# A change to a kernel

A Trainium2 kernel in raw Bass. Each change is traced through the code before it is run; then its result is given, and at the end why.

## The inputs

From the reference program:

~~~python
D_MODEL = 2048
BATCH = 1
SEQ = 256
DEPTH = 1
POOL_WIDTH = D_MODEL // 2
POOL_WINDOWS = (2, 4, 8, 16)
POOL_GROUPS = len(POOL_WINDOWS)
POOL_GROUP_DIM = POOL_WIDTH // POOL_GROUPS
SB_HEAD_DIM = 128
SB_HEADS = (D_MODEL // 2) // SB_HEAD_DIM
SB_WIDTH = SB_HEADS * SB_HEAD_DIM
N_BRANCHES = 2
IN_WIDTH = POOL_WIDTH + 3 * SB_WIDTH + N_BRANCHES * D_MODEL
D_FF = 4 * D_MODEL
Q_BLOCK = 128
N_MOD = 6
EPS = 1e-6
ATTN_WIDTH = D_MODEL // 2
ATTN_HEAD_DIM = 128
ATTN_HEADS = ATTN_WIDTH // ATTN_HEAD_DIM
DILATED_BRANCHES = ((128, 1), (512, 4), (2048, 16))
ROPE_THETA = 500000.0
ROPE_DIM = ATTN_HEAD_DIM // 4
HG_WIDTH = D_MODEL - ATTN_WIDTH
HG_EXPAND = 128
HG_HEADS = HG_WIDTH // HG_EXPAND
HG_CHUNK = 64
MIX_WIDTH = ATTN_WIDTH + HG_WIDTH
IN_COLS = 3 * ATTN_WIDTH + 4 * HG_WIDTH
D_FF_2 = 4 * D_MODEL
_drawn_inputs = setup_inputs
def setup_inputs(seed=0):
    out = dict(first_inputs(seed))
    for name, value in second_inputs(seed + 1).items():
        if name != "x":
            out[name + "_2"] = value
    return out
def setup_inputs(seed=0):
    import zlib
    import numpy as np
    out = dict(_drawn_inputs(seed))
    spreads = {}
    factors = {'norm1_w': 5.295,
     'q_norm_w': 8.0,
     'k_norm_w': 8.0,
     'pool_scale': 3.775,
     'norm1_w_2': 4.807,
     'q_norm_w_2': 8.0,
     'k_norm_w_2': 8.0,
     'attn_out_norm_w_2': 36.458,
     'hg_lb_logits_2': 8.0,
     'hg_norm_w_2': 8.0,
     'norm2_w_2': 11.031,
     'norm2_w': 3.852}
    for name, (base, spread) in spreads.items():
        noise = np.random.default_rng([zlib.crc32(name.encode()), seed]).standard_normal(out[name].shape)
        drawn = base * np.exp(spread * noise) if base else spread * noise
        out[name] = __import__('jax').numpy.asarray(drawn.astype(out[name].dtype))
    for name, factor in factors.items():
        out[name] = (out[name] * factor).astype(out[name].dtype)
    return out
~~~

## The kernel

This version passes the check below. Parts that the changes do not touch are left out, as marked.

~~~python
import math
from contextlib import ExitStack
import numpy as np
import concourse.bass as bass
from concourse import mybir
F32 = mybir.dt.float32
F32R = mybir.dt.float32r
I32 = mybir.dt.int32
ALU = mybir.AluOpType
ACT = mybir.ActivationFunctionType
AX = mybir.AxisListType.X
D = 2048
S = 256
KT = D // 128
# ... lines 15 to 18 left out
INV_SQRT = float(1.0 / np.sqrt(128.0))
# ... lines 20 to 27 left out
DIL0 = 541
ANG0 = 479
GM0 = 544
PIECES = ([(n, 0, 2) for n in range(12)]
          + [(n, 0, 4) for n in range(12, 16)] + [(0, 2, 4), (1, 2, 4)]
# ... lines 33 to 38 stand in the diff
    i = np.arange(128)
    s, t = i[:, None], i[None, :]
    sq = {
        "ident": (s == t),
        "lt": (s < t),
        "neglt": np.where(s < t, 0.0, -BIG),
        "nge": -(s >= t).astype(np.float32),
        "nones": -np.ones((128, 128)),
        "ones": np.ones((128, 128)),
# ... lines 48 to 77 left out
    c_f = np.broadcast_to(freq.astype(np.float32)[None, :], (128, 16))
    out = {"sq": c_sq, "st": c_st, "pool": c_pool, "tm": c_t, "lm": c_l, "cc": c_c, "cn": c_n, "freq": c_f}
    return {k: np.ascontiguousarray(v, dtype=np.float32) for k, v in out.items()}
def two_pi_parts(scale):
    left = [math.pi * 2 * scale]
    parts = []
    rest = 2 * math.pi
    for bits in (9, 9, 9):
# ... lines 86 to 88 left out
        parts.append(v * scale)
# ... lines 90 to 94 left out
def heads(ap):
    return ap.rearrange("p (h d) -> p h d", d=128)
# ... lines 97 to 105 left out
def weight_plan(I):
# ... lines 107 to 114 left out
    def spread(part, groups, a, b, gap=12):
        todo = [c for g in groups for c in g + [None] * gap][:-gap]
        n, mixed, done = b - a, list(part[:a]), 0
        for i, item in enumerate(part[a:b]):
# ... lines 119 to 136 left out
    quarter = [[("s", (q, t), v[:, t, 0:2, q * 512:(q + 1) * 512]) for t in range(16)] for q in range(4)]
# ... lines 138 to 162 left out
        self.slot, self.land, self.before = [0] * n, [0] * n, [None] * n
# ... lines 164 to 208 left out
    out, at = [], 0
# ... lines 210 to 242 left out
class Blocks:
    def __init__(self):
        self.all = block_table()
        self.starts = {b[2]: q for q, b in enumerate(self.all)}
        self.by_end, self.bank, self.ev, self.prev, self.at = {}, [], [], [], {}
        self.sum_of, self.head = [], []
        counts, owner, pair, parts = {"act": 0, "dve": 0}, [[None, None] for _ in range(4)], 0, {}
        for q, (name, n, at, ticks) in enumerate(self.all):
# ... lines 251 to 295 left out
def program(nc, I, C, out):
# ... lines 297 to 299 left out
    with ExitStack() as ctx:
        def sb(name, shape, dt=F32, stack=ctx):
            return stack.enter_context(nc.sbuf_tensor(name, shape, dt))
        def sem(name):
            return ctx.enter_context(nc.semaphore(name))
        PS = ctx.enter_context(nc.psum_tensor("PS", [128, 8, 512], F32))
# ... lines 306 to 311 left out
        ACC = sb("ACC", [128, D])
        G = sb("G", [128, D])
        SQ = sb("SQ", [128, 2 * 128])
        VC = sb("VC", [128, 112])
        BC = sb("BC", [128, 192])
        CS = sb("CS", [128, 64])
        MOD = sb("MOD", [128, 8, KT])
        SM = sb("SM", [128, 160])
        SS = sb("SS", [128, 13])
        NT = sb("NT", [128, 3, 32])
        ident, ones = SQ[:, 0:128], SQ[:, 128:256]
# ... lines 323 to 334 left out
        TMP = sb("TMP", [128, 2, 512], F32, phase)
# ... lines 336 to 397 left out
        E2 = TMP[:, :, :].rearrange("p t n -> p (t n)")[:, 0:768].rearrange("p (b x) -> p b x", b=2)
# ... lines 399 to 412 left out
        R2 = SM[:, 128:160].rearrange("p (b x) -> p b x", b=4)
        MS2 = SM[:, 8:40].rearrange("p (a t h) -> p a t h", a=2, t=2)
        RS2 = SM[:, 40:72].rearrange("p (a t h) -> p a t h", a=2, t=2)
        OS = SM[:, 72:88].rearrange("p (t h) -> p t h", t=2)
        OR = SM[:, 88:104].rearrange("p (t h) -> p t h", t=2)
# ... lines 418 to 436 left out
        at, vcol = 0, {}
        vectors = [("norm1_w", 16), ("norm2_w", 16), ("norm1_w_2", 16), ("norm2_w_2", 16), ("pool_scale", 8),
                   ("attn_out_norm_w_2", 8), ("q_norm_w", 1), ("k_norm_w", 1), ("hg_norm_w_2", 1)]
        for name, n in vectors:
            vcol[name] = at
            at += n
        nvec = at
        def vc(name, t=0):
            return VC[:, vcol[name] + t:vcol[name] + t + 1]
        s_raw = [sem(f"raw{i}_landed") for i in range(6)]
        s_c, s_sq, s_vec, s_x, s_pw = sem("c_landed"), sem("sq_landed"), sem("vec_landed"), sem("x_landed"), sem("pw_landed")
        s_gb, s_b2, s_cc, s_out = sem("gbias_landed"), sem("b2_landed"), sem("cc_landed"), sem("out_stored")
        s_cl, s_lg, s_pos = sem("cl_landed"), sem("logits_landed"), sem("pos_landed")
# ... lines 450 to 456 stand in the diff
        s_n1, s_dg, s_xnT, s_xT, s_hx, s_ah, s_al = (sem("norm1_cols"), sem("norm1_diagonals"), sem("norm1_turned"), sem("norm1_xT"),
                                                     sem("norm1_mod"), sem("a_hi"), sem("a_lo"))
        s_poolA, s_poolT, s_poolB, s_bh, s_bl = (sem("pool_mixed"), sem("pool_copied"), sem("pool_mapped"), sem("b_hi"),
                                                 sem("b_lo"))
        s_qsq, s_msr, s_rs, s_qkn = sem("qk_squares"), sem("qk_sums"), sem("rsqrt_step"), sem("qk_normed")
        s_stT, s_stq, s_stZ, s_stx, s_ste, s_stE, s_st3, s_stO = [sem("stick_" + x) for x in (
            "turned", "qk", "z", "softplus", "masked", "e", "a", "o")]
        s_str, s_sth, s_stl = sem("stick_constants"), sem("stick_hi"), sem("stick_lo")
        s_mg, s_mT, s_mh, s_ml = sem("merged"), sem("m_turned"), sem("m_hi"), sem("m_lo")
        s_x1, s_ssq = sem("x_added"), sem("x_squares")
        s_nd, s_nsq, s_ndg, s_nR, s_nT, s_nv, s_nh, s_nl = [sem("norm_" + x) for x in (
            "cols", "sqrt", "diagonals", "rows", "turned", "scaled", "hi", "lo")]
        s_half = sem("first_half_done")
        s_fc, s_fr, s_fs, s_fl, s_fp = sem("f_low_part"), sem("f_relu"), sem("f_square"), sem("f_lo"), sem("f_gated")
        s_ct, s_lb, s_lbe, s_gs, s_f, s_ln = (sem("ct_rounded"), sem("lb_difference"), sem("lb_made"), sem("gate_sigmoid"),
                                              sem("forget"), sem("log_forget"))
        s_lfh, s_lfl, s_hm, s_he, s_hq, s_hp, s_hv, s_hk, s_hc, s_ho, s_oo = [sem("hg_" + x) for x in (
            "lf_hi", "lf_lo", "cums", "decays", "scaled", "pairs", "summed", "k7", "carry", "o", "o_copied")]
        s_an, s_trig, s_rsq, s_rms, s_rpn, s_rp = [sem("rope_" + x) for x in ("angle", "trig", "squares", "sums", "normed", "turned")]
        s_dT, s_dq, s_dZ, s_dm, s_dx, s_dp, s_dW, s_dc, s_dO, s_do = [sem("dil_" + x) for x in (
            "turned", "qk", "scores", "max", "exp", "weighted", "p_turned", "p_copied", "o", "o_scaled")]
        s_osq, s_osr, s_on, s_hs, s_hT, s_hh, s_hl = [sem("mix_" + x) for x in (
            "squares", "sums", "normed", "gated", "turned", "hi", "lo")]
        s_asq, s_att, s_aT, s_ath, s_atl = [sem("attn_" + x) for x in ("squares", "scaled", "turned", "hi", "lo")]
        s_ccr = sem("cc_rounded")
# ... lines 482 to 488 stand in the diff
            if not by_pe:
                reduced[b, g] = 8 * len(reduced)
            for n in range(4):
                fin.setdefault(tick + (n if by_pe else 4 + (3 * n + 1) // 2), []).append((b, g, n))
            if g in (2, 5):
                gates[b, g] = 4 * len(gates)
            else:
                diags[b, g] = 8 * len(diags)
                mods += 2 if g in (1, 4) else 1
                cols[b, g] = mods
# ... lines 499 to 503 left out
            return {"wo": 0, "ff2": 8, "ob": 16, "fg2": 24}[name] + 2 * n + t + 1
        block = ctx.enter_context(nc.Block())
        @block.sync
        def _(e):
# ... lines 508 to 514 stand in the diff
                    e.wait_ge(s_ev[eng], count)
                    e.dma_start(X[:, :, :], I["x"][0].rearrange("(t p) d -> p t d", p=128)).then_inc(s_x, 16)
                if st.before[i]:
                    what, count = st.before[i]
                    e.wait_ge(s_lo if what == "lo" else s_ada, count)
# ... lines 520 to 526 left out
        def _(e):
            def mm(o, l, r, start, stop):
                return e.matmul(o, l, r, start=start, stop=stop, skip_group_check=True)
            def turn(o, i):
                return e.transpose(o, i, ident)
# ... lines 532 to 536 left out
            def chunk(j, q, c, last, hi, lo, k0, norm=None):
                e.wait_ge(s_lo, j + 1)
                b = bl.bank[q]
                for kk in range(2):
                    k = k0 + 2 * c + kk
# ... lines 542 to 544 left out
                    for t in range(2):
                        if c + kk == 0:
                            bank_free(q, t)
                        o, ts = PS[:, b + t, :], slice(t * 128, t * 128 + 128)
                        mm(o, hi[:, k, ts], h, c + kk == 0, False)
                        mm(o, hi[:, k, ts], l, False, False)
                        m = mm(o, lo[:, k, ts], h, False, last and kk == 1)
                m.then_inc(s_wdone, 1)
            def chunk_end(j, q, c, hi, lo, k0):
                e.wait_ge(s_lo, j + 1)
                for t in range(2):
                    o, ts = PS[:, bl.bank[q] + t, :], slice(t * 128, t * 128 + 128)
                    for kk in range(2):
                        k = k0 + 2 * c + kk
                        h, l = wh(j)[:, kk * 512:(kk + 1) * 512], wl(j)[:, kk * 512:(kk + 1) * 512]
                        mm(o, hi[:, k, ts], h, False, False)
                        mm(o, hi[:, k, ts], l, False, False)
                        m = mm(o, lo[:, k, ts], h, False, kk == 1)
                    m.then_inc(s_wdone if t else s_half, 1)
            def chunk_t(j, q, c, both, norm=None):
                e.wait_ge(s_lo, j + 1)
                b = bl.bank[q]
                for kk in range(2):
# ... lines 568 to 570 left out
                    for i in range(4):
                        cols = slice(kk * 512 + i * 128, kk * 512 + (i + 1) * 128)
# ... lines 573 to 578 left out
            e.wait_ge(s_sq, 16)
            e.wait_ge(s_vec, 16 * (len(vectors) + 2))
            e.transpose(PS[:, 4, 0:nvec], stage[0:nvec, 0, :], ident[0:nvec, 0:nvec])
            e.transpose(PS[:, 4, 128:224], stage[0:96, 1, :], ident[0:96, 0:96])
            e.transpose(PS[:, 4, 256:352], stage[0:96, 2, :], ident[0:96, 0:96]).then_inc(s_vecT, 1)
            for i in range(8):
                b = 4 + i % 3
                if i == 0:
                    e.wait_ge(s_vc, 3)
                    e.wait_ge(s_x, 16)
                    e.wait_ge(s_dg, 2)
                if i > 2:
                    e.wait_ge(s_xT, i - 2)
                for k in (2 * i, 2 * i + 1):
                    for t in range(2):
                        at = (k % 2) * 256 + t * 128
                        m = mm(PS[:, b, at:at + 128], X[:, t, k * 128:(k + 1) * 128], TMP[:, t, 0:128], k % 2 + t == 0, True)
                m.then_inc(s_xnT, 1)
            def quarter(q):
# ... lines 598 to 607 stand in the diff
                    e.wait_ge(s_g, gates[1, 2] + n)
                else:
                    e.wait_ge(s_atl, 8)
                mm(PS[:, 7, :], ones, ACC[:, n * 512:(n + 1) * 512], True, True).then_inc(s_sum, 1)
            def pool_mix(g):
# ... lines 613 to 701 left out
            def root_rows(at):
                inst, _, rs = norms[at][:3]
                e.wait_ge(s_ndg, 3 * inst + 2)
                mm(PS[:, 0, 0:256], ones, rs[:, 0, :], True, True).then_inc(s_nR, 1)
            def hgrn(i, s):
# ... lines 707 to 732 left out
                elif s in (4, 5):
                    part = s - 4
# ... lines 735 to 859 left out
            for j in range(AUP):
# ... lines 861 to 865 left out
                for kk in range(2):
# ... lines 867 to 869 left out
                    for t in range(2):
                        if begins and kk == 0:
                            bank_free(q, t)
                        o, ts = PS[:, b + t, :], slice(t * 128, t * 128 + 128)
# ... lines 874 to 926 left out
        def _(e):
            def af(o, i, f, **kw):
                return e.activation(o, i, f, **kw)
            done = [0]
            def feed(upto):
                while done[0] < min(upto + 1, NW):
# ... lines 933 to 940 left out
                    af(wh(j), raw_at(i), ACT.Copy).then_inc(s_hi, 1)
                    done[0] += 1
            def sqrt_of_norm(count):
                e.wait_ge(s_nd, count)
                return af(SS[:, 10:12], SS[:, 10:12], ACT.Sqrt)
            def preload_sqrt():
                af(SS[:, 12:13], ident[:, 0:1], ACT.Sqrt)
            e.wait_ge(s_c, 32)
            af(CS[:, 0:32], CS[:, 32:64], ACT.Sigmoid).then_inc(s_cs, 1)
            e.wait_ge(s_x, 16)
            for t in range(2):
# ... lines 952 to 964 stand in the diff
            def evac(q, t):
                name, n, at, ticks = bl.all[q]
                ps = PS[:, bl.bank[q] + t, :]
                done_at = at + ticks
                if name in ("in1", "part"):
                    dst = in1_home(n, t)
                    if bl.ev[q][t][0] == "act":
                        e.wait_ge(s_wdone, done_at)
                        af(dst, ps, ACT.Copy).then_inc(s_ev["act"], 1)
                    elif name == "in1" and 2 <= n < 6:
# ... lines 975 to 977 left out
                        af(TMP[:, t, :], dst, ACT.Square).then_inc(s_qsq, 1)
# ... lines 979 to 982 left out
                elif name in ("ff1", "fg1"):
# ... lines 984 to 988 left out
                    af(mem["rl"][:, t, :].rearrange("p (a s) -> p a s", s=256), two, ACT.Copy).then_inc(s_fc, 1)
                elif name in ("ff2", "fg2") and n < 4:
                    mem = M1 if name == "ff2" else M2
                    e.wait_ge(s_wdone, done_at)
                    af(mem["acc"][:, t, n * 512:(n + 1) * 512], ps, ACT.Copy).then_inc(s_ev["act"], 1)
                elif name == "in2":
                    n = IN2_ORDER[n]
                    which, half = n // 2, n % 2
                    cols = slice(half * 512, (half + 1) * 512)
                    e.wait_ge(s_wdone, done_at)
                    if which < 3:
                        if n == 0 and t == 0:
                            e.wait_ge(s_f, 16)
                        af(QK[:, which, t, cols], ps, ACT.Copy).then_inc(s_ev["act"], 1)
                    elif which == 5:
                        af(HG[:, 1, t, cols], ps, ACT.Copy).then_inc(s_ev["act"], 1)
# ... lines 1005 to 1010 left out
                elif name == "oa":
# ... lines 1012 to 1014 left out
                    af(HG[:, 1 + n // 2, t, (n % 2) * 512:(n % 2) * 512 + 512], ps, ACT.Copy).then_inc(s_ev["act"], 1)
# ... lines 1016 to 1027 left out
            def squares(name, n, t):
# ... lines 1029 to 1036 left out
                af(dump, X[:, t, n * 512:(n + 1) * 512], ACT.Square, accum_out=SS[:, at:at + 1]).then_inc(s_ssq, 1)
# ... lines 1038 to 1043 left out
            def norm_tile(at, i):
                inst, mod, _, hn, hi, _ = norms[at]
                b_col = MOD[:, 4 * (mod // 2) + 2 * (mod % 2) + 1, :]
                for k in (2 * i, 2 * i + 1):
                    e.wait_ge(s_nv, 16 * inst + k + 1)
                    af(hi[:, k, :], hn[:, k % 4, :], ACT.Identity, bias=b_col[:, k:k + 1]).then_inc(s_nh, 1)
            def norm_begin(at):
# ... lines 1051 to 1054 left out
                af(SS[:, 10:12], SS[:, 10:12], ACT.Sqrt).then_inc(s_nsq, 1)
                e.wait_ge(s_mod, cols[mod // 2, 4 if mod % 2 else 1])
# ... lines 1057 to 1063 left out
            def pool_copy(g):
                e.wait_ge(s_poolA, g + 1)
                af(PT[:, 2 * g:2 * g + 2, :].rearrange("p a b -> p (a b)"), PS[:, 4, :], ACT.Copy).then_inc(s_poolT, 1)
            def pool_split(g):
                e.wait_ge(s_poolB, g + 1)
                for c in range(2):
# ... lines 1070 to 1072 left out
                    af(BH[:, k, :], PS[:, 5, c * 256:c * 256 + 256], ACT.Copy, scale=vc("pool_scale", k)).then_inc(s_bh, 1)
            def stick(h, s):
                b = h % 2
                qk, e1, e3 = QKT[:, b, :], E1[:, b, :], E3[:, b, :]
                if s == 0:
# ... lines 1078 to 1080 left out
                    if h == 0:
                        e.wait_ge(s_vc, 4)
                        e.wait_ge(s_stat, 16)
                        af(STR[:, :], ST[:, 128:512], ACT.Copy)
                        af(IR[:, :], ident, ACT.Copy).then_inc(s_str, 1)
                    if h > 1:
                        e.wait_ge(s_stE, h - 1)
                    af(qk[:, 0:256], PS[:, 4, 0:256], ACT.Copy, scale=SM[:, 0:1]).then_inc(s_stq, 1)
                    af(qk[:, 256:512], PS[:, 4, 256:512], ACT.Copy, scale=vc("k_norm_w")).then_inc(s_stq, 1)
                elif s == 2:
# ... lines 1091 to 1095 left out
                    af(e1, e1, ACT.Exp, scale=-1.0).then_inc(s_stx, 1)
                    e.wait_ge(s_stx, 3 * h + 2)
                    af(e1, e1, ACT.Ln, bias=1.0).then_inc(s_stx, 1)
# ... lines 1099 to 1101 left out
                elif s == 7:
                    e.wait_ge(s_stO, h + 1)
                    af(BH[:, 8 + h, :], PS[:, 7, 0:256], ACT.Copy).then_inc(s_bh, 1)
            def mixed(k):
                e.wait_ge(s_mT, k + 1)
                af(AH[:, k, :], PS[:, 4 + k % 4, 0:256], ACT.Copy).then_inc(s_mh, 1)
            def hgrn(i, s):
                h, t = i // 2, i % 2
                hs = slice(h * 128, (h + 1) * 128)
                if s == 0:
# ... lines 1112 to 1114 left out
                    af(LFH[:, :], HK[:, 1, t, hs], ACT.Copy).then_inc(s_lfh, 1)
                elif s == 1:
# ... lines 1117 to 1125 left out
                    af(XT[:, :], PS[:, 7, 0:256], ACT.Copy).then_inc(s_he, 1)
                elif s == 5 and t == 1:
# ... lines 1128 to 1130 left out
                    af(A2[:, 128:256], PS[:, 7, 256:384], ACT.Copy).then_inc(s_hc, 1)
                elif s == 7:
                    e.wait_ge(s_ho, i + 1)
                    af(HG[:, 0, t, hs], PS[:, 7, 384:512], ACT.Copy).then_inc(s_oo, 1)
# ... lines 1135 to 1146 left out
            def dilated(h, s):
# ... lines 1148 to 1150 left out
                if s == 0:
# ... lines 1152 to 1157 left out
                    af(QT2[:, b, :], PS[:, 4, :], ACT.Copy).then_inc(s_dq, 1)
                elif s == 3:
# ... lines 1160 to 1162 left out
                    af(p[:, 0:128], PS[:, 5, 0:128], ACT.Exp, bias=rr[:, 2:3], scale=INV_SQRT).then_inc(s_dx, 1)
                    af(p[:, 128:384], PS[:, 5, 128:384], ACT.Exp, bias=rr[:, 3:4], scale=INV_SQRT).then_inc(s_dx, 1)
                elif s == 6:
# ... lines 1166 to 1168 left out
                    af(pt, PS[:, 6, 0:384], ACT.Copy).then_inc(s_dc, 1)
                elif s == 8:
                    e.wait_ge(s_dO, h + 1)
                    e.wait_ge(s_dp, 4 * h + 4)
                    af(QK[:, 0, 0, hs], PS[:, 7, 0:128], ACT.Copy, scale=rr[:, 6:7]).then_inc(s_do, 1)
                    af(QK[:, 0, 1, hs], PS[:, 7, 128:256], ACT.Copy, scale=rr[:, 7:8]).then_inc(s_do, 1)
# ... lines 1175 to 1182 left out
            def mix_split(k):
                e.wait_ge(s_hT, k + 1)
                af(MHI[:, k, :], PS[:, 4 + 2 * (k % 2), 0:256], ACT.Copy, scale=vc("hg_norm_w_2")).then_inc(s_hh, 1)
            def attn_squares(t):
# ... lines 1187 to 1191 left out
                af(MP[:, :], QK[:, 0, t, :], ACT.Square, accum_out=SM[:, 124 + t:125 + t]).then_inc(s_asq, 1)
            def attn_scale():
                e.wait_ge(s_rs, RSQ["attn"])
                for t in range(2):
                    af(QK[:, 0, t, :], QK[:, 0, t, :], ACT.Copy, scale=SM[:, 126 + t:127 + t]).then_inc(s_att, 1)
            def attn_split(k):
                e.wait_ge(s_aT, k + 1)
                af(AH[:, k, :], PS[:, 4 + k % 4, 0:256], ACT.Copy, scale=vc("attn_out_norm_w_2", k)).then_inc(s_ath, 1)
            def side(j):
# ... lines 1201 to 1220 left out
                if j == IN2 + 4:
                    e.wait_ge(s_b2, 32)
                    af(CT[:, 0:1024], EX[:, :], ACT.Copy).then_inc(s_ct, 1)
                if j == IN2 + 5:
                    af(CT[:, 1024:1152], QP[:, 0:128], ACT.Copy).then_inc(s_ct, 1)
                if j == IN2 + 8:
                    e.wait_ge(s_lb, 1)
                    for i in range(2):
                        af(LB[:, i, :], QK[:, 1, 0, :], ACT.Sigmoid, scale=(1.0, -1.0)[i]).then_inc(s_lbe, 1)
# ... lines 1230 to 1239 left out
                if j == DIL0:
                    e.wait_ge(s_cc, 32)
                    af(CNR[:, :], CCN[:, 384:768], ACT.Copy)
                    af(IR2[:, :], ident, ACT.Copy).then_inc(s_ccr, 1)
# ... lines 1244 to 1260 left out
                if j == OA + 7:
                    attn_scale()
                if OA + 8 <= p < OA + 12:
                    attn_split(2 * (p - OA - 8))
                    attn_split(2 * (p - OA - 8) + 1)
# ... lines 1266 to 1272 stand in the diff
                        ff_square(q, t)
                if side_first(j):
                    side(j)
                for q, t in bl.ended(j):
# ... lines 1277 to 1283 stand in the diff
                if not side_first(j):
                    side(j)
        @block.vector
        def _(e):
            def tt(o, a, b, op):
                return e.tensor_tensor(o, a, b, op)
            def ts(o, a, s1, s2, op0, op1):
                if s2 is None:
                    return e.tensor_scalar(o, a, s1, None, op0)
                return e.tensor_scalar(o, a, s1, s2, op0, op1)
            def stt(o, a, s, b, op0, op1):
                return e.scalar_tensor_tensor(out=o, in0=a, scalar=s, in1=b, op0=op0, op1=op1)
            def red(o, i, op):
                return e.tensor_reduce(o, i, AX, op)
            done = [0]
            def item(i):
                kind, info, _ = st.items[i]
                if kind == "w":
                    j = st.j[i]
                    e.wait_ge(s_hi, j + 1)
                    tt(wl(j), raw_at(i), f32(wh(j)), ALU.subtract).then_inc(s_lo, 1)
                    return
                e.wait_ge(s_raw[st.slot[i]], st.land[i])
                if kind == "s":
                    q, t = info
                    acc = ACC[:, 1024 * (q % 2):1024 * (q % 2) + 1024]
                    if t == 0:
                        if q == 0:
                            e.wait_ge(s_cs, 2)
                        o = ts(acc, raw_at(i), CS[:, 0:1], None, ALU.mult, None)
                    else:
                        e.wait_ge(s_ada, st.ada[i] - 1)
                        o = stt(acc, raw_at(i), CS[:, t:t + 1], acc, ALU.mult, ALU.add)
                    o.then_inc(s_ada, 1)
                    return
                blk, g, t, h = info
                acc = ACC[:, h * 1024:(h + 1) * 1024]
                col = CS[:, 16 * blk + t:16 * blk + t + 1]
                if t == 0:
                    at = order.index((blk, g))
                    if h == 0 and at > 0:
                        before = order[at - 1]
                        if before in gates:
                            e.wait_ge(s_g, gates[before] + 4)
                        else:
                            e.wait_ge(s_diag, diags[before] + 8)
                    o = ts(acc, raw_at(i), col, None, ALU.mult, None)
                else:
                    e.wait_ge(s_ada, st.ada[i] - 2)
                    o = stt(acc, raw_at(i), col, acc, ALU.mult, ALU.add)
                o.then_inc(s_ada, 1)
            def feed(upto):
                while done[0] < len(st.items) and st.j[done[0]] <= upto:
# ... lines 1337 to 1355 stand in the diff
                    e.wait_ge(s_ah, k + 1)
                    tt(AL[:, k, :], xT[:, k, :], f32(AH[:, k, :]), ALU.subtract).then_inc(s_al, 1)
# ... lines 1358 to 1364 stand in the diff
                    part = ACC[:, cols_n]
                if g in (2, 5):
                    if n == 0:
                        if (b, g) == (0, 2):
                            e.wait_ge(s_gb0, 16)
                        else:
                            e.wait_ge(s_gb, 4 * gates[b, g])
                    tt(G[:, cols_n], part, G[:, cols_n], ALU.add).then_inc(s_g, 1)
                    return
                dst = MOD[:, 4 * b + {0: 1, 1: 0, 3: 3, 4: 2}[g], :]
                tt(heads(part), heads(part), ident.unsqueeze(1).broadcast_to([128, 4, 128]), ALU.mult).then_inc(s_diag, 1)
                e.wait_ge(s_diag, diags[b, g] + 2 * n + 1)
                red(dst[:, 4 * n:4 * n + 4], heads(part), ALU.add).then_inc(s_diag, 1)
# ... lines 1378 to 1380 left out
                tt(dst, dst, BC[:, 96 * b + 16 * g:96 * b + 16 * g + 16], ALU.add).then_inc(s_mod, 1)
                if g in (1, 4):
                    nw = vcol[("norm1_w" if g == 1 else "norm2_w") + ("" if b == 0 else "_2")]
                    e.wait_ge(s_mod, cols[b, g] - 1)
                    stt(dst, dst, 1.0, VC[:, nw:nw + 16], ALU.add, ALU.mult).then_inc(s_mod, 1)
            def add_x(name, n, t, ps, tmp, ev):
                c = slice(n * 512, (n + 1) * 512)
                tt(tmp, ps, G[:, c], ALU.mult).then_inc(s_ev["dve"], 1)
                e.wait_ge(s_ev["dve"], ev)
                tt(X[:, t, c], X[:, t, c], tmp, ALU.add).then_inc(s_x1, 1)
            def evac(q, t):
# ... lines 1392 to 1394 left out
                c = slice(n % 4 * 512, n % 4 * 512 + 512)
                if name in ("in1", "part"):
                    if bl.ev[q][t][0] == "dve":
                        part = dst = in1_home(n, t)
# ... lines 1399 to 1405 left out
                        tt(dst, ps, part, ALU.add).then_inc(s_ev["dve"], 1)
# ... lines 1407 to 1411 left out
                elif name == "bup":
# ... lines 1413 to 1417 left out
                    tt(SG[:, t, c], SG[:, t, c], SB[:, t, c], ALU.add).then_inc(s_mg, 1)
# ... lines 1419 to 1429 left out
                elif name in ("ff1", "fg1"):
# ... lines 1431 to 1434 left out
                    tt(low, two, low, ALU.add).then_inc(s_ev["dve"], 1)
                elif name in ("ff2", "fg2") and n >= 4:
# ... lines 1437 to 1446 left out
                    if n < 28:
                        tt(acc, ps, acc, ALU.add).then_inc(s_ev["dve"], 1)
                        if n >= 24:
# ... lines 1450 to 1455 left out
                            tt(X[:, t, c], X[:, t, c], acc, ALU.add).then_inc(s_fp, 1)
# ... lines 1457 to 1465 left out
                elif name == "in2":
# ... lines 1467 to 1469 left out
                    if which in (3, 6):
# ... lines 1471 to 1473 left out
                        stt(dst, ps, HD ** -0.5 if which == 3 else 1.0, dst, ALU.mult, ALU.mult).then_inc(s_ev["dve"], 1)
                    elif which == 4:
# ... lines 1476 to 1481 left out
                        tt(TS[:, t, :], TS[:, t, :], LB[:, 0, cols_h], ALU.add).then_inc(s_f, 1)
                        e.wait_ge(s_f, f0 + 2)
                        ts(HK[:, 0, t, cols_h], TS[:, t, :], -1.0, 1.0, ALU.mult, ALU.add).then_inc(s_f, 1)
                        e.wait_ge(s_f, f0 + 3)
                        ts(TS[:, t, :], TS[:, t, :], 2.0 ** -64, None, ALU.max, None).then_inc(s_f, 1)
# ... lines 1487 to 1504 left out
            def gated_first(n, t):
# ... lines 1506 to 1511 left out
                tt(X[:, t, c], X[:, t, c], o, ALU.add).then_inc(s_oag, 1)
            def norm_tile(at, i):
# ... lines 1514 to 1516 left out
                for k in (2 * i, 2 * i + 1):
# ... lines 1518 to 1520 left out
                    stt(hn[:, k % 4, :], o, a_col[:, k:k + 1], rs[:, 1, :], ALU.mult, ALU.mult).then_inc(s_nv, 1)
            def norm_low(at, i):
                inst, mod, _, hn, hi, lo = norms[at]
                b_col = MOD[:, 4 * (mod // 2) + 2 * (mod % 2) + 1, :]
                for k in (2 * i, 2 * i + 1):
                    e.wait_ge(s_nh, 16 * inst + k + 1)
                    stt(lo[:, k, :], hn[:, k % 4, :], b_col[:, k:k + 1], f32(hi[:, k, :]), ALU.add, ALU.subtract).then_inc(s_nl, 1)
            def norm_begin(at):
                inst, mod, rs = norms[at][:3]
                e.wait_ge(s_ssq, 8 * inst + 8)
                red(SS[:, 8:10], SS[:, 0:8].rearrange("p (t n) -> p t n", t=2), ALU.add).then_inc(s_nd, 1)
# ... lines 1532 to 1587 left out
            def hgrn(i, s):
# ... lines 1589 to 1607 left out
                elif s in (4, 5):
                    part = s - 4
                    at = 512 * part
                    e.wait_ge(s_hp, 2 * i + part + 1)
# ... lines 1612 to 1617 left out
                    e.wait_ge(s_hv, 6 * i + 2 * part + 1)
                    tt(MP[:, at:at + 256], MP[:, at:at + 256], MP[:, at + 256:at + 512], ALU.add).then_inc(s_hv, 1)
                    if part == 1:
                        e.wait_ge(s_hv, 6 * i + 4)
                        tt(MP[:, 0:256], MP[:, 0:256], MP[:, 512:768], ALU.add).then_inc(s_hv, 1)
# ... lines 1623 to 1625 left out
                        tt(A2[:, 0:128], MP[:, 0:128], MP[:, 128:256], ALU.add).then_inc(s_hv, 1)
            def angles(step):
                n = 3 + 6 * (step - 1)
                if step == 0:
# ... lines 1630 to 1633 left out
                    for t in range(2):
                        ts(ang[:, t * 16:(t + 1) * 16], CF, pf[:, t:t + 1], None, ALU.mult, None).then_inc(s_an, 1)
                elif step < 4:
                    scale = (2.0 ** 24, 2.0 ** 12, 1.0)[step - 1]
                    magic = 12582912.0
                    e.wait_ge(s_an, n)
                    ts(kk, ang, float(1.0 / (2 * np.pi * scale)), magic, ALU.mult, ALU.add).then_inc(s_an, 1)
                    e.wait_ge(s_an, n + 1)
                    ts(kk, kk, -magic, None, ALU.add, None).then_inc(s_an, 1)
                    for i, part in enumerate(two_pi_parts(scale)):
                        e.wait_ge(s_an, n + 2 + i)
                        stt(ang, kk, -part, ang, ALU.mult, ALU.add).then_inc(s_an, 1)
                else:
                    e.wait_ge(s_an, n)
                    ts(ang, ang, float(np.float32(np.pi)), -float(np.float32(np.pi)), ALU.min, ALU.max).then_inc(s_an, 1)
                    e.wait_ge(s_an, n + 1)
                    ts(half_pi, ang, -1.0, None, ALU.mult, None).then_inc(s_an, 1)
# ... lines 1651 to 1653 left out
                    ts(half_pi, half_pi, -1.0, float(np.pi / 2), ALU.mult, ALU.add).then_inc(s_an, 1)
            def rope(r, s):
# ... lines 1656 to 1658 left out
                if s == 0:
                    e.wait_ge(s_rsq, r + 1)
                    red(MS2[:, a, t, hh], heads(RT), ALU.add).then_inc(s_rms, 1)
                elif s == 3:
# ... lines 1663 to 1682 left out
                    tt(x2, p[2], p[3], ALU.add).then_inc(s_rp, 1)
            def dilated(h, s):
# ... lines 1685 to 1687 left out
                if s == 2:
# ... lines 1689 to 1691 left out
                    red(rr[:, 0:1], Z[:, 0:128], ALU.max).then_inc(s_dm, 1)
                    red(rr[:, 1:2], Z[:, 128:384], ALU.max).then_inc(s_dm, 1)
                    e.wait_ge(s_dm, 3 * h + 2)
                    ts(rr[:, 2:4], rr[:, 0:2], -INV_SQRT, None, ALU.mult, None).then_inc(s_dm, 1)
                elif s == 4:
# ... lines 1697 to 1699 left out
                    red(rr[:, 4:5], p[:, 0:128], ALU.add).then_inc(s_dp, 1)
                    red(rr[:, 5:6], p[:, 128:384], ALU.add).then_inc(s_dp, 1)
                    e.wait_ge(s_dp, 4 * h + 3)
                    e.reciprocal(rr[:, 6:8], rr[:, 4:6]).then_inc(s_dp, 1)
            def mix_sum(half, t):
                e.wait_ge(s_osq, 2 * half + t + 1)
                red(OS[:, t, half * 4:half * 4 + 4], heads(MP[:, 512 * t:512 * t + 512]), ALU.add).then_inc(s_osr, 1)
# ... lines 1707 to 1725 left out
            def side(j):
# ... lines 1727 to 1729 left out
                for n in range(2, 6):
                    for t in range(2):
                        if j == 2 * n + 67 + t:
                            i = 2 * (n - 2) + t + 1
                            e.wait_ge(s_qsq, i)
                            red(MS[:, n // 2 - 1, t, n % 2 * 4:n % 2 * 4 + 4], heads(TMP[:, t, :]), ALU.add).then_inc(s_msr, 1)
# ... lines 1736 to 1770 left out
                    attn_split(2 * (p - OA - 8) + 1)
                n, t = divmod(j - OB - 1, 4)
                if 0 <= n < 4 and t < 2:
                    gated_first(n, t)
                for b, g, n in fin.get(p, ()):
# ... lines 1776 to 1803 stand in the diff
                if j in norms:
                    for q, t in bl.ended(j):
                        evac(q, t)
                    norm_begin(j)
                    feed(j + look(j))
                else:
                    if j in SUMS[1:]:
                        quarter(SUMS.index(j))
                    feed(j + look(j))
                    for q in range(1, 4):
                        if 0 <= j - SUMS[q] - 2 < 2:
                            quarter_low(q, j - SUMS[q] - 2, 2)
# ... lines 1816 to 1825 left out
        def _(e):
            steps = [0]
            def rsqrt(dst, src, n):
                w = dst.shape[-1]
                x, y, z = NT[:, 0, 0:w], NT[:, 1, 0:w], NT[:, 2, 0:w]
                def scale(o, a, s1, s2):
# ... lines 1832 to 1834 left out
                    e.tensor_scalar(o, a, s1, s2, ALU.mult, ALU.add).then_inc(s_rs, 1)
# ... lines 1836 to 1839 left out
                scale(x, src, 1.0 / n, EPS)
                scale(y.bitcast(I32), x.bitcast(I32), -0.5, 1597463007.0)
                scale(x, x, -0.5, 0.0)
                for i in range(3):
                    step(z, y, y, ALU.mult)
                    step(z, z, x, ALU.mult)
                    scale(z, z, 1.0, 1.5)
                    step(dst if i == 2 else y, z, y, ALU.mult)
            def ada_reduce(b, g):
                e.wait_ge(s_ada, st.group_last[b, g][1])
                for n in range(8):
                    part = ACC[:, n * 256:(n + 1) * 256]
                    e.partition_all_reduce(part, part, 128, bass.bass_isa.ReduceOp.add).then_inc(s_red, 1)
            e.dma_start(SQ[:, :], C["sq"]).then_inc(s_sq, 16)
# ... lines 1854 to 1927 left out
~~~

## The check

Each version is built for the chip and then run in the instruction-level simulator with its race detector on. The run must end, and the outputs must be finite and agree with the reference within bounds. A version can fail by a data race, a semaphore race, a deadlock, NaN or inf, wrong values, a read of memory that it has not written, or a refusal by the build. The simulator fills memory that was never written with NaN and refuses most reads of bytes that still belong to an earlier tile. The race detector takes semaphore waits and drains, with what follows from them, as order. Queue order serves between TensorE's matmuls and transposes, except in the row-tile case below; on another engine it does not order a compute instruction's write after an earlier compute instruction's read, whatever the distance. It also counts as data races, when nothing orders them, two engines on one PSUM bank and 32-partition quadrant, reads included; two matmuls from different row tiles of one tiling mode into one bank and quadrant; and two Pool instructions in which different Q7 cores both read or both write the same 16 partitions, the cores being counted from each operand's start partition. A wait on an engine's compute instruction covers its earlier compute instructions. Most reads of SBUF or PSUM bytes last written under another tensor's name are refused, padding included.

## Change 1, to the kernel above

~~~diff
--- before.py
+++ after.py
@@ -33,6 +33,10 @@
           + [(0, 4, 6), (1, 4, 6)] + [(n, 2, 6) for n in range(2, 6)]
           + [(n, 6, 8) for n in range(6)] + [(n, 2, 8) for n in range(6, 12)] + [(n, 4, 8) for n in range(12, 16)])
 SUMS = (0, 21, 41, 61)
+def sum_parts(q):
+    return ((0, 1), (1, 4)) if q == 0 else ((0, 4),)
+def summed(q, part):
+    return (0, 2, 3, 4)[q] + part + 1
 CONST_SQ = ["ident", "ones"]
 CONST_ST = ["lt", "neglt", "nge", "nones"]
 def constants():
@@ -450,7 +454,6 @@
         s_hi, s_lo, s_ada, s_wdone = sem("w_hi"), sem("w_lo"), sem("ada_acc"), sem("w_used")
         s_ev = {"act": sem("bank_read_act"), "dve": sem("bank_read_dve")}
         s_sum, s_mod, s_g, s_diag = sem("ada_summed"), sem("mod_made"), sem("gate_made"), sem("ada_columns")
-        s_qdg = sem("quarter_columns")
         s_red = sem("ada_reduced")
         s_sga, s_sgb, s_stat, s_gb0 = sem("gate_a"), sem("gate_b"), sem("st_landed"), sem("first_gbias_landed")
         s_cs, s_vecT, s_vc = sem("silu_c"), sem("vec_turned"), sem("vec_copied")
@@ -482,7 +485,7 @@
         s_oag, s_rpn2 = sem("oa_gated"), sem("rope_products")
         order = [(0, 2), (0, 3), (0, 4), (0, 5), (1, 0), (1, 1), (1, 3), (1, 4), (1, 2), (1, 5)]
         fin, gates, cols, diags, reduced = {}, {}, {}, {}, {}
-        mods = 12
+        mods = 3 * summed(3, 0)
         for b, g in order:
             by_pe = (b, g) == (1, 2)
             tick = OA + 12 if by_pe else st.group_last[b, g][0]
@@ -508,7 +511,7 @@
             e.dma_start(CS[:, 32:48], I["c"][0].rearrange("(p t) -> p t", t=16)).then_inc(s_c, 16)
             e.dma_start(CS[:, 48:64], I["c_2"][0].rearrange("(p t) -> p t", t=16)).then_inc(s_c, 16)
             for i, (kind, info, src) in enumerate(st.items):
-                if i == 5:
+                if i == 1:
                     e.dma_start(X[:, :, :], I["x"][0].rearrange("(t p) d -> p t d", p=128)).then_inc(s_x, 16)
                 if i == st.item_of[AUP + 12]:
                     eng, count = evac_of[bl.at["in1", 15]][1]
@@ -598,10 +601,13 @@
                 e.wait_ge(s_ada, st.group_last["q", q][1])
                 e.wait_ge(s_xT, 8)
                 if q > 0:
-                    e.wait_ge(s_mod, 3 * q)
-                for g in range(2):
-                    at = 1024 * (q % 2) + 512 * g
-                    mm(PS[:, 6 + g, :], ones, ACC[:, at:at + 512], True, True).then_inc(s_sum, 1)
+                    e.wait_ge(s_mod, 3 * summed(q, 0) - 3)
+                for k0, k1 in sum_parts(q):
+                    for k in range(k0, k1):
+                        for g in range(2):
+                            at = 1024 * (q % 2) + 512 * g + 128 * k
+                            m = mm(PS[:, 6 + (k0 > 0), 4 * g + k:4 * g + k + 1], ACC[:, at:at + 128], ones[:, 0:1], True, True)
+                    m.then_inc(s_sum, 1)
             def ada_sum(n):
                 e.wait_ge(s_ada, st.group_last[1, 2][1])
                 if n > 0:
@@ -952,13 +958,22 @@
                 af(SG[:, t, :], X[:, t, :], ACT.Square, accum_out=SS[:, 8 + t:9 + t]).then_inc(s_n1, 1)
             e.wait_ge(s_n1, 3)
             af(SS[:, 10:12], SS[:, 10:12], ACT.Sqrt).then_inc(s_n1, 1)
+            e.wait_ge(s_vecT, 1)
+            af(VC[:, 0:nvec], PS[:, 4, 0:nvec], ACT.Copy).then_inc(s_vc, 1)
+            af(BC[:, 0:96], PS[:, 4, 128:224], ACT.Copy).then_inc(s_vc, 1)
+            af(BC[:, 96:192], PS[:, 4, 256:352], ACT.Copy).then_inc(s_vc, 1)
+            e.wait_ge(s_sq, 16)
+            e.wait_ge(s_n1, 5)
+            for t in range(2):
+                af(TMP[:, t, 0:128], ident, ACT.Identity, scale=SS[:, 10 + t:11 + t]).then_inc(s_dg, 1)
+            e.wait_ge(s_vc, 3)
+            af(SM[:, 0:1], vc("q_norm_w"), ACT.Copy, scale=INV_SQRT).then_inc(s_vc, 1)
             for i in range(8):
                 e.wait_ge(s_xnT, i + 1)
                 af(xT[:, 2 * i:2 * i + 2, :].rearrange("p a s -> p (a s)"), PS[:, 4 + i % 3, :], ACT.Copy).then_inc(s_xT, 1)
-            def quarter(q, part, parts):
-                e.wait_ge(s_mod, 3 * q + 3)
-                n = 4 // parts
-                for k in range(4 * q + n * part, 4 * q + n * part + n):
+            def quarter(q, k0, k1):
+                e.wait_ge(s_mod, 3 * summed(q, 0 if q or k1 == 1 else 1))
+                for k in range(4 * q + k0, 4 * q + k1):
                     a, b = MOD[:, 0, k:k + 1], MOD[:, 1, k:k + 1]
                     af(AH[:, k, :], xT[:, k, :], ACT.Identity, scale=a, bias=b)
                     af(xT[:, k, :], xT[:, k, :], ACT.Identity, scale=a, bias=b).then_inc(s_ah, 1)
@@ -1266,7 +1281,8 @@
             for j in range(NW + 3):
                 if j == 0:
                     feed(0)
-                    quarter(0, 0, 1)
+                    for k0, k1 in sum_parts(0):
+                        quarter(0, k0, k1)
                 feed(j + look(j))
                 for q, t in bl.ended(j - 1):
                     if bl.all[q][0] in ("ff1", "fg1"):
@@ -1277,7 +1293,8 @@
                     evac(q, t)
                 for q in range(1, 4):
                     if 0 <= j - SUMS[q] - 1 < 2:
-                        quarter(q, j - SUMS[q] - 1, 2)
+                        k0 = 2 * (j - SUMS[q] - 1)
+                        quarter(q, k0, k0 + 2)
                 if j in norms:
                     norm_begin(j)
                 squares_due(j)
@@ -1337,19 +1354,15 @@
                     item(done[0])
                     done[0] += 1
             def quarter(q):
-                cols_q = slice(4 * q, 4 * q + 4)
-                for g, row in ((0, 1), (1, 0)):
-                    four = heads(PS[:, 6 + g, :])
-                    e.wait_ge(s_sum, 2 * q + g + 1)
-                    tt(four, four, ident.unsqueeze(1).broadcast_to([128, 4, 128]), ALU.mult).then_inc(s_qdg, 1)
-                    e.wait_ge(s_qdg, 4 * q + 2 * g + 1)
-                    red(MOD[:, row, cols_q], four, ALU.add).then_inc(s_qdg, 1)
-                    e.wait_ge(s_qdg, 4 * q + 2 * g + 2)
-                    bias = BC[:, 16 * g + 4 * q:16 * g + 4 * q + 4]
-                    tt(MOD[:, row, cols_q], MOD[:, row, cols_q], bias, ALU.add).then_inc(s_mod, 1)
-                nw = vcol["norm1_w"] + 4 * q
-                e.wait_ge(s_mod, 3 * q + 2)
-                stt(MOD[:, 0, cols_q], MOD[:, 0, cols_q], 1.0, VC[:, nw:nw + 4], ALU.add, ALU.mult).then_inc(s_mod, 1)
+                for part, (k0, k1) in enumerate(sum_parts(q)):
+                    cols_q = slice(4 * q + k0, 4 * q + k1)
+                    e.wait_ge(s_sum, summed(q, part))
+                    for g, row in ((0, 1), (1, 0)):
+                        bias = BC[:, 16 * g + 4 * q + k0:16 * g + 4 * q + k1]
+                        tt(MOD[:, row, cols_q], PS[:, 6 + (k0 > 0), 4 * g + k0:4 * g + k1], bias, ALU.add).then_inc(s_mod, 1)
+                    nw = vcol["norm1_w"] + 4 * q
+                    e.wait_ge(s_mod, 3 * summed(q, part) - 1)
+                    stt(MOD[:, 0, cols_q], MOD[:, 0, cols_q], 1.0, VC[:, nw + k0:nw + k1], ALU.add, ALU.mult).then_inc(s_mod, 1)
             def quarter_low(q, part, parts):
                 n = 4 // parts
                 for k in range(4 * q + n * part, 4 * q + n * part + n):
@@ -1358,7 +1371,7 @@
             def ada_made(b, g, n):
                 cols_n = slice(n * 512, (n + 1) * 512)
                 if (b, g) == (1, 2):
-                    e.wait_ge(s_sum, 8 + n + 1)
+                    e.wait_ge(s_sum, summed(3, 0) + n + 1)
                     part = PS[:, 7, :]
                 else:
                     e.wait_ge(s_red, reduced[b, g] + 2 * n + 2)
@@ -1776,28 +1789,20 @@
                     ada_made(b, g, n)
             e.wait_ge(s_cs, 1)
             tt(CS[:, 0:32], CS[:, 0:32], CS[:, 32:64], ALU.mult).then_inc(s_cs, 1)
-            for i in range(9):
+            for i in range(5):
                 item(i)
             e.wait_ge(s_n1, 2)
             ts(SS[:, 10:12], SS[:, 8:10], 1.0 / D, EPS, ALU.mult, ALU.add).then_inc(s_n1, 1)
-            item(9)
+            for i in range(5, 7):
+                item(i)
             e.wait_ge(s_n1, 4)
             e.reciprocal(SS[:, 10:12], SS[:, 10:12]).then_inc(s_n1, 1)
-            e.wait_ge(s_sq, 16)
-            e.wait_ge(s_n1, 5)
-            for t in range(2):
-                ts(TMP[:, t, 0:128], ident, SS[:, 10 + t:11 + t], None, ALU.mult, None).then_inc(s_dg, 1)
-            e.wait_ge(s_vecT, 1)
-            e.tensor_copy(VC[:, 0:nvec], PS[:, 4, 0:nvec]).then_inc(s_vc, 1)
-            e.tensor_copy(BC[:, 0:96], PS[:, 4, 128:224]).then_inc(s_vc, 1)
-            e.tensor_copy(BC[:, 96:192], PS[:, 4, 256:352]).then_inc(s_vc, 1)
-            e.wait_ge(s_vc, 3)
-            ts(SM[:, 0:1], vc("q_norm_w"), INV_SQRT, None, ALU.mult, None).then_inc(s_vc, 1)
-            for i in range(10, 16):
+            for i in range(7, 16):
                 item(i)
             done[0] = 16
             for j in range(NW + 3):
                 if j == 0:
+                    e.wait_ge(s_vc, 3)
                     quarter(0)
                     feed(0)
                     quarter_low(0, 0, 1)
~~~

### Trace

1. Hunks in order.
- New helpers `sum_parts(q)` and `summed(q, part)`.
- `s_qdg` is removed.
- `mods` becomes `3 * summed(3, 0)`.
- Sync: the first `X` load moves from item 5 to item 1 (`s_x`).
- TensorE `quarter`: one-column matmuls with `ACC` as the stationary operand into banks 6 and 7; new `s_mod` wait; one `s_sum` increment per part.
- ScalarE takes over the copies from bank 4 into `VC` and `BC`, the `TMP` diagonals and `SM[:, 0:1]` (`s_vc`, `s_dg`); its `quarter` takes `k0, k1`.
- Two ScalarE call sites follow.
- VectorE `quarter` reads PSUM columns directly; `ada_made` waits on `summed(3, 0) + n + 1`.
- VectorE prologue: items regrouped, copies removed, `wait_ge(s_vc, 3)` added.

2. Counts. `summed`: (0,0)=1, (0,1)=2, (1,0)=3, (2,0)=4, (3,0)=5. TensorE increments `s_sum` twice for q=0 and once each for q=1..3, total 5. VectorE waits `s_sum` at 1, 2, 3, 4, 5, which matches. Each part adds three to `s_mod`: 3, 6, 9, 12, 15. `mods` = 15 replaces 12, as five parts replace four, so `cols[b, g]` shifts by three with the increments. `ada_made` for (1,2) waits 6..9, and `ada_sum` yields the sixth to ninth increments.

3. TensorE wait `3 * summed(q, 0) - 3`: q=1 gives 6, q=2 gives 9, q=3 gives 12. These are the last VectorE increments of quarter q-1, after its reads of banks 6 and 7. For q≥1, `k0` = 0, so only bank 6 is written, columns 0..7. The overwrite follows the reads.

4. Do parts 0 and 1 of q=0 collide? Part 0 writes bank 6, columns 0 and 4. Part 1 has `k0` = 1 and writes bank 7, columns 1..3 and 5..7. VectorE reads bank 6 after `s_sum` ≥ 1 while TensorE writes bank 7: different banks. It reads bank 7 after `s_sum` ≥ 2. The increment sits on the last matmul of each part, and the Trainium skill, "PSUM — Partial Sum Buffer", states that matmuls complete in program order. VectorE part 0 reads `PS[:, 6, 0:1]` and `PS[:, 6, 4:5]`; part 1 reads `PS[:, 7, 1:4]` and `PS[:, 7, 5:8]`. Every column read was written.

5. Values. The matmul gives `out[m] = sum_p ACC[p, at+m]`, on partition m. The old code broadcast the sums, masked with `ident` and reduced per 128-column head, leaving on partition p the sum of column `128k + p`. The two agree. Every matmul has `start` set; that clears the bank's bits, not the data, and nothing accumulates, so earlier columns survive. Shapes: stationary [128,128] fp32, moving [128,1], output [128,1]. Each `tt` has one PSUM input.

6. Does bank 6 clash with the norm-1 turns, `b = 4 + i % 3`? `e.wait_ge(s_xT, 8)` in `quarter` puts all ScalarE reads of banks 4..6 before the first write.

7. Reuse of `ACC`. Quarter 2's item t=0 writes `ACC[:, 0:1024]`, which TensorE read in quarter 0, parts 0 and 1. VectorE waits `s_sum` ≥ 2 at j=0, after items 0..15 and before any later item. Quarter 1's items write the other half. Quarter 3 reuses quarter 1's half; `quarter(1)` runs at j=21 before `feed`, waiting `s_sum` ≥ 3, which covers all eight matmuls, as the old wait at 4 did. The positions given by `st.j` are left out and not changed by the diff.

8. VectorE neighbours on `MOD`. Part 0: two `tt` write rows 1 and 0, column 0 (`s_mod` 1, 2); the wait at `3*1-1` = 2 precedes the in-place `stt` (3). Part 1 writes columns 1..3 (4, 5), waits 5, then 6. For q=3: 13, 14, wait 14, then 15. ScalarE `quarter(0,0,1)` waits 3 and reads column 0 while VectorE writes columns 1..3: disjoint SBUF bytes. `quarter(0,1,4)` has q=0, `k1`=4, so waits `3*summed(0,1)` = 6. For q=1 both halves wait 9, with k = 4,5 then 6,7; q=3 waits 15. `s_ah` still counts in k order, 16 in all.

9. Moved ScalarE block. Bank 4 is read after `s_vecT` ≥ 1; TensorE rewrites it at i=0 after `s_vc` ≥ 3 and `s_dg` ≥ 2. ScalarE alone now increments both, in queue order. `SM[:, 0:1]` reads `VC` on the same engine after `wait_ge(s_vc, 3)`. The diagonals read `SS[:, 10:12]` after `s_n1` ≥ 5, the reciprocal's increment (squares 1, 2; `ts` 3; Sqrt 4; reciprocal 5), and `ident` after `s_sq` ≥ 16. `scale` as an SBUF [128,1] pointer is legal; Copy with an immediate scale multiplies as `ts` did.

10. Waits removed from VectorE: `s_sq`, `s_n1` ≥ 5, `s_vecT`, `s_vc` ≥ 3. The last returns before `quarter(0)` and covers `BC` and `VC`. `s_sq` follows through `s_vecT`, since TensorE waits `s_sq` before the transposes, so later `ident` reads are ordered. `s_n1` ≥ 5 follows through ScalarE's wait, `s_dg`, TensorE's wait, then `s_sum` ≥ 1; later VectorE writes to `SS[:, 10:12]` and `TMP` thus come after ScalarE's diagonal reads and writes. Does `SM[:, 0:1]` have an ordered reader? `stick` waits `s_vc` ≥ 4 at h=0.

11. Deadlock? VectorE runs items 0..4, then waits `s_n1` ≥ 2, which needs `X`, issued at i=1. Items 0..15 are the sixteen "s" items of quarter 0 and need only their DMAs, `s_cs` and `s_ada`. Sync's slot waits on `s_ada` for items 6 to 21 need items 0 to 15, which do not depend on ScalarE's new block. ScalarE waits `s_n1` ≥ 5; VectorE reaches the reciprocal after items 5, 6 and Sqrt, which precedes that wait. The vector loads behind `s_vec` are left out, but TensorE's transposes are its first instructions. No cycle forms. The first `X` load is alone in flight on `s_x`.

12. Bank 7 in `ada_sum` at n=0. The last q-read of bank 7 is now part 1 of q=0. TensorE waited `s_mod` ≥ 6 at q=1, which covers it. Later TensorE writers of bank 6 need quarter 3's reads done; the printed lines do not show those writers' waits. The reads remain VectorE instructions at j=61, and any later VectorE increment awaited covers them. A wait on `s_mod` with a literal count in unprinted lines cannot be checked.

13. Weighing. Counts on `s_sum`, `s_mod`, `s_vc`, `s_dg` and `s_ah` agree on all trips, every read PSUM column is written, and the moved block keeps its orders. The riskiest new access is VectorE reading bank 6 while TensorE still runs part 1 of q=0; `6 + (k0 > 0)` sends part 1 to bank 7, and `e.wait_ge(s_sum, summed(q, part))` closes it. The remaining doubt is the reuse of bank 6 after quarter 3, in unprinted lines. The version is expected to pass.

Verdict before the run: it passes the check (chance of passing: 77 in 100).

### Result

The version passed the check. It also gave the right result on a Trainium2 chip.

## Why change 1 passed

A near version failed with a data race:

~~~text
PsumBankConflict: PSUM bank conflict (core 0): DVE READ(PS) and the earlier PE WRITE(PS) both use PSUM bank 6, partitions 0-31, and nothing orders them: the earlier instruction is PE instruction #43 and engine DVE is only synchronized with PE instructions through #37.
Prior Instruction I-2575 :  PE Matmult out=[dt.float32@PS_set+3079:[[4096, 128], [1, 1]]] in=[dt.float32@SQ_set+128:[[256, 128], [1, 1]], dt.float32@ACC_set+896:[[2048, 128], [1, 128]]] start_tensor_calc=True stop_tensor_calc=True tile_size=(128, 128) tile_position=(0, 0)  update:S[ada_summed]++1
[cut]
~~~

From that version to this one:

~~~diff
--- before.py
+++ after.py
@@ -607,5 +607,5 @@
                         for g in range(2):
                             at = 1024 * (q % 2) + 512 * g + 128 * k
-                            m = mm(PS[:, 6, 4 * g + k:4 * g + k + 1], ACC[:, at:at + 128], ones[:, 0:1], True, True)
+                            m = mm(PS[:, 6 + (k0 > 0), 4 * g + k:4 * g + k + 1], ACC[:, at:at + 128], ones[:, 0:1], True, True)
                     m.then_inc(s_sum, 1)
             def ada_sum(n):
@@ -1360,5 +1360,5 @@
                     for g, row in ((0, 1), (1, 0)):
                         bias = BC[:, 16 * g + 4 * q + k0:16 * g + 4 * q + k1]
-                        tt(MOD[:, row, cols_q], PS[:, 6, 4 * g + k0:4 * g + k1], bias, ALU.add).then_inc(s_mod, 1)
+                        tt(MOD[:, row, cols_q], PS[:, 6 + (k0 > 0), 4 * g + k0:4 * g + k1], bias, ALU.add).then_inc(s_mod, 1)
                     nw = vcol["norm1_w"] + 4 * q
                     e.wait_ge(s_mod, 3 * summed(q, part) - 1)
~~~

The weakest place is the split of quarter 0 into the parts `(0, 1)` and `(1, 4)`. VectorE waits `e.wait_ge(s_sum, summed(q, part))`, which is 1 for part 0 and covers only the two matmuls into columns 0 and 4. TensorE then runs the six matmuls of part 1 with no further wait.

The deciding rule is in the Trainium skill, "PSUM — Partial Sum Buffer": two engines on one bank and quadrant collide even at disjoint columns. The check counts that as a race.

The near version wrote and read both parts in `PS[:, 6, ...]`. Its message names a matmul reading `ACC_set+896` and updating `ada_summed`: `512 * 1 + 128 * 3` = 896, so g=1, k=3 and an even q. Its number, #43, gives q=0: three transposes and 32 norm-1 matmuls make 35, part 0 ends at #37 and part 1 at #43. It is the last matmul of part 1. Its output offset 3079 is 6 × 512 + 7, bank 6, column `4 * g + k` = 7. VectorE was synchronized through #37 and the write is #43; the gap of six is part 1. The message is cut before the reading instruction. In the printed code, the VectorE reads of `PS` that come after `s_sum` ≥ 1 and before `s_sum` ≥ 2 are part 0's two `tt` into `MOD`, so the read is one of them.

`PS[:, 6 + (k0 > 0), ...]` in both the `mm` and the `tt` moves part 1 to bank 7, read only after `s_sum` ≥ 2. For q ≥ 1 the single increment follows all eight matmuls.

The trace in hindsight. Step 4 decided it: part 0 in bank 6, part 1 in bank 7, with `s_sum` waits at 1 and 2. The near version's message confirms that this was the real risk. Step 7 (`st.j`), step 11 (the loads behind `s_vec`) and step 12 (later writers of bank 6, literal `s_mod` counts) rested on left-out lines. The pass settles them for the checker: no race on bank 6 after quarter 3, no stale `s_mod` count, no deadlock.

To carry over. When a group of matmuls is split so that a reader starts after the first part's increment, check which PSUM bank the later parts write: the same bank and quadrant conflicts even at disjoint columns, unless the two are ordered, as when the reader's wait covers those matmuls too or those matmuls wait for the reader.
